# A change to a kernel

A Trainium2 kernel in raw Bass. Each change is traced through the code before it is run; then its result is given, and at the end why.

## The inputs

From the reference program:

~~~python
D_MODEL = 1024
BATCH = 1
SEQ = 512
DEPTH = 1
MIX_WIDTH = D_MODEL
ATT_WIDTH = MIX_WIDTH // 2
RWKV_WIDTH = MIX_WIDTH - ATT_WIDTH
HD_ATT = 64
H_ATT = ATT_WIDTH // HD_ATT
HD_RWKV = 64
H_RWKV = RWKV_WIDTH // HD_RWKV
Q_LORA = 256
KV_LATENT = 128
IDX_HEADS = 8
IDX_DIM = 64
TOPK_MAX = 256
Q_BLOCK = 128
NUM_BUCKETS = 32
MAX_DISTANCE = 128
DECAY_LORA = 64
AAA_LORA = 64
GATE_LORA = 160
GN_EPS = 64e-5
ATT_COLS = Q_LORA + KV_LATENT + IDX_DIM + IDX_HEADS
RWKV_COLS = 3 * RWKV_WIDTH + DECAY_LORA + AAA_LORA + GATE_LORA
IN_COLS = ATT_COLS + RWKV_COLS
D_FF = -(-8 * D_MODEL // 768) * 256
NORM_EPS = 1e-6
DEPTH_2 = 2
CHUNK = 64
RMS_EPS = 1e-6
D_FF_2 = 2816
POOL_WINDOWS = (2, 4, 8, 16)
POOL_GROUP = D_MODEL // 8
POOL_WIDTH = POOL_GROUP * len(POOL_WINDOWS)
FOX_HEADS = 8
FOX_HEAD_DIM = D_MODEL // (2 * FOX_HEADS)
FOX_WIDTH = FOX_HEADS * FOX_HEAD_DIM
AB_IN = POOL_WIDTH + 3 * FOX_WIDTH + FOX_HEADS
AB_MIX = POOL_WIDTH + FOX_WIDTH
MLA_HEADS = 16
MLA_V = 64
def setup_inputs(seed=0):
    out = dict(first_inputs(seed))
    for name, value in second_inputs(seed + 1).items():
        if name != "x":
            out[name + "_2"] = value
    return out
def setup_inputs(seed=0):
    import zlib
    import numpy as np
    out = dict(_drawn_inputs(seed))
    spreads = {}
    factors = {'mix_post_norm': 2.98,
     'ffn_post_norm': 3.696,
     'q_norm': 4.289,
     'kv_norm': 4.446,
     'idx_k_norm': 4.831,
     'w_decay_up': 8.0,
     'a0': 3.581,
     'k_k': 8.0,
     'k_a': 3.007,
     'ln_x_gain': 4.314,
     'ln_x_bias': 8.0,
     'mla_q_norm_2': 8.0,
     'mla_kv_norm_2': 8.0}
    for name, (base, spread) in spreads.items():
        noise = np.random.default_rng([zlib.crc32(name.encode()), seed]).standard_normal(out[name].shape)
        drawn = base * np.exp(spread * noise) if base else spread * noise
        out[name] = __import__('jax').numpy.asarray(drawn.astype(out[name].dtype))
    for name, factor in factors.items():
        out[name] = (out[name] * factor).astype(out[name].dtype)
    return out
~~~

## The kernel

This version passes the check below. Parts that the changes do not touch are left out, as marked.

~~~python
import math
from collections import namedtuple
from contextlib import ExitStack
import numpy as np
import concourse.bass as bass
from concourse import mybir
F32 = mybir.dt.float32
F32R = mybir.dt.float32r
I32 = mybir.dt.int32
ALU = mybir.AluOpType
ACT = mybir.ActivationFunctionType
AX = mybir.AxisListType
P = 128
T = 512
D = 1024
KD = D // P
# ... lines 17 to 19 left out
TB = T // P
C = 64
# ... lines 22 to 28 left out
RING = 4
WC = 256
SLOT = KD * WC
# ... lines 32 to 47 left out
    at, out = base, {}
# ... lines 49 to 63 left out
    def __init__(self):
        self.segments, self.order, self.n, self.mark, self.splits = {}, [], 0, 0, 0
    def add(self, name, count, src, marks=2, split=True):
        s = {"name": name, "n0": self.n, "count": count, "src": src, "marks": marks, "mark0": self.mark,
             "split": split, "split0": self.splits}
        self.segments[name] = s
        self.order.append(s)
        self.n += count
        self.mark += marks * count
        self.splits += count * split
# ... lines 74 to 78 left out
    def tile(self, name, c, k):
        s = self.segments[name]
        return s["mark0"] + k + 1 + s["marks"] * c
# ... lines 82 to 84 left out
class Core:
    def __init__(self, nc, ctx, io, plan):
        self.nc, self.ctx, self.io, self.plan = nc, ctx, io, plan
        sb = lambda name, shape, dt=F32: ctx.enter_context(nc.sbuf_tensor(name, shape, dt))
# ... lines 89 to 92 left out
        self.coef = sb("coef", [P, 64])
# ... lines 94 to 97 left out
        self.ring = sb("ring", [P, RING, SLOT])
        self.fh = self.fl = self.fx = None
        self.rs = sb("rs", [P, T])
        self.bank = [ctx.enter_context(nc.psum_tensor(f"bank{i}", [P, 512], F32)) for i in range(8)]
        self.loaded = [sem(f"chunk_loaded{i}") for i in range(RING)]
        self.tiles_done, self.high_done, self.low_done = sem("tiles_done"), sem("high_done"), sem("low_done")
        self.dsa_bias_in, self.dsa_weights_in, self.dsa_values_in = sem("dsa_bias_in"), sem("dsa_weights_in"), sem("dsa_values_in")
# ... lines 105 to 111 stand in the diff
        a, b = CONST[name]
        return self.const[:, a:b]
# ... lines 114 to 128 left out
        dst = self.ring[:, n % RING, 0:a * b].rearrange("p (a b) -> p a b", a=a)
        sp.dma_start(dst, src).then_inc(self.loaded[n % RING], 16)
class SumOfSquares:
    def __init__(self, K, st, tag, src, dst, bank):
        self.K, self.src, self.dst, self.bank = K, src, dst, bank
        self.s_sq, self.s_add, self.s_sum = st.sems(f"{tag}_squared", f"{tag}_added", f"{tag}_summed")
    def square(self, k):
        self.K.nc.scalar.activation(self.dst[k], self.src[k], ACT.Square).then_inc(self.s_sq, 1)
    def add(self, e, ops):
        d = self.dst
        for k in range(1, len(d) - 1):
            e.wait_ge(self.s_sq, k + 1)
            last = ops.tensor_tensor(d[0], d[0], d[k], ALU.add)
            if k < len(d) - 2:
                e.drain()
        if len(d) > 2:
            last.then_inc(self.s_add, 1)
    def columns(self, pe):
        K, d = self.K, self.dst
# ... lines 148 to 155 left out
        K = self.K
        K.nc.scalar.activation(K.warm[:, :], K.k("eps")[:, 0:1], ACT.Sqrt)
class Rstd:
    def __init__(self, K, st, tag, bank, out, width, sums=None):
        self.K, self.bank, self.out, self.width, self.sums = K, bank, out, width, sums
        self.col = st.sb(f"{tag}_root", [P, TB])
        self.value = K.bank[out][:, :]
        self.s_root, self.s_inv, self.s_out = st.sems(f"{tag}_root", f"{tag}_inverse", f"{tag}_spread")
    def root(self, act):
        K = self.K
        if self.sums:
            act.wait_ge(self.sums.s_sum, 1)
        K.nc.scalar.activation(self.col[:, :], K.bank[self.bank][:, 0:TB], ACT.Sqrt, bias=K.k("eps")[:, 0:1],
                               scale=1.0 / self.width).then_inc(self.s_root, 1)
    def invert(self, dve):
        dve.wait_ge(self.s_root, 1)
        self.K.nc.vector.reciprocal(self.col[:, :], self.col[:, :]).then_inc(self.s_inv, 1)
    def spread(self, pe):
        K = self.K
        pe.wait_ge(self.s_inv, 1)
        for b in range(TB):
            last = pe.matmul(K.bank[self.out][:, b * P:(b + 1) * P], self.col[:, b:b + 1].broadcast_to([P, P]), K.k("ident"),
                             start=True, stop=True)
        last.then_inc(self.s_out, 1)
def tiles_of(x):
    return [x[:, k, :] for k in range(KD)]
class Ahead:
    DONE = KD - 2
    def __init__(self, K, st, gain, exact=False):
        self.K, self.gain, self.exact = K, gain, exact
        self.s_sq, self.s_hh, self.s_lo, self.s_acc = st.sems("next_squared", "next_high", "next_low", "next_squares_added")
    def scalar(self, k):
        K = self.K
# ... lines 189 to 193 left out
        K = self.K
# ... lines 195 to 198 left out
    def add(self, pool):
        K = self.K
        for k in range(1, self.DONE):
            pool.wait_ge(self.s_sq, k + 1)
            K.nc.gpsimd.tensor_tensor(K.h[:, 0, :], K.h[:, 0, :], K.h[:, k, :], ALU.add)
            if k < self.DONE - 1:
                pool.drain()
            else:
                pool.drain().then_inc(self.s_acc, 1)
# ... lines 208 to 234 stand in the diff
            last = pe.matmul(K.bank[5][:, b * P:(b + 1) * P], self.col[:, b:b + 1].broadcast_to([P, P]), K.k("ident"), start=True, stop=True)
        last.then_inc(self.s_spread, 1)
# ... lines 237 to 253 stand in the diff
        self.acc, self.sq, self.scaled, self.cross = room[0:3], room[3:5], room[5:7], room[7:9]
        self.s_h, self.s_sq, self.s_cross, self.s_acc, self.s_pair, self.s_own, self.s_sum, self.s_root = st.sems(
            "h", "squared", "crossed", "added", "pair", "own_sums", "sums", "root")
    def scalar(self, n, bank):
        K, act = self.K, self.K.nc.scalar
# ... lines 259 to 267 left out
        K = self.K
# ... lines 269 to 274 left out
        K, c = self.K, self.coef(KD - 1)
# ... lines 276 to 290 left out
        K, last, ones = self.K, (KD - 1) % 2, self.K.k("ones")[:, 0:1]
        col = lambda a, b: K.bank[6][:, a:b]
        part = lambda x, b: x[:, b * P:(b + 1) * P]
# ... lines 294 to 307 left out
    def root(self, act):
        K = self.K
        act.wait_ge(self.s_own, 1)
        K.nc.scalar.activation(K.post_inv, K.bank[6][:, 0:8:2], ACT.Sqrt, bias=K.k("eps")[:, 0:1], scale=1.0 / D).then_inc(self.s_root, 1)
    def inverse(self, dve):
        dve.wait_ge(self.s_root, 1)
        self.K.nc.vector.reciprocal(self.K.post_inv, self.K.post_inv)
class MixNorm:
    def __init__(self, K, st, coef, gain, shift):
        self.K, self.coef, self.gain, self.shift = K, coef, gain, shift
        self.s_u, self.s_root, self.s_inv, self.s_post, self.s_norm, self.s_h = st.sems(
            "new_squares", "root", "inverse", "post_spread", "norm_spread", "normed")
    def spread(self, pe):
        K = self.K
        for col, bank, s, first in ((K.post_inv, 5, self.s_post, None), (K.next_inv, 7, self.s_norm, self.s_inv)):
            if first:
                pe.wait_ge(first, 1)
            for b in range(TB):
                last = pe.matmul(K.bank[bank][:, b * P:(b + 1) * P], col[:, b:b + 1].broadcast_to([P, P]), K.k("ident"), start=True, stop=True)
            last.then_inc(s, 1)
    def new_squares(self, dve):
        K, v = self.K, self.K.nc.vector
# ... lines 330 to 339 left out
    def root(self, act):
        K = self.K
        act.wait_ge(self.s_u, 1)
        K.nc.scalar.activation(K.next_inv, K.next_inv, ACT.Sqrt, bias=K.k("eps")[:, 0:1], scale=1.0 / D).then_inc(self.s_root, 1)
    def inverse(self, dve):
        dve.wait_ge(self.s_root, 1)
        self.K.nc.vector.reciprocal(self.K.next_inv, self.K.next_inv).then_inc(self.s_inv, 1)
    def update(self, dve, k):
        K, v = self.K, self.K.nc.vector
# ... lines 349 to 357 left out
    def high(self, act, k, dst):
        act.wait_ge(self.s_h, k + 1)
        return self.K.nc.scalar.activation(dst, self.K.h[:, k, :], ACT.Identity, bias=self.shift(k))
# ... lines 361 to 368 stand in the diff
        self.mix = MixNorm(K, st, *mix) if mix else None
        self.pieces = K.plan.segments[first]["n0"] if (defer or source or mix) and not self.prev else None
        if defer or mix:
            self.hh, self.hl = K.fh, K.fl
        elif sec.act:
# ... lines 374 to 391 stand in the diff
    def high(self, act, name, r, words=SLOT):
        K, s = self.K, self.K.plan.segments[name]
# ... lines 394 to 404 left out
    def low(self, dve, name, r, words=SLOT):
        K, s = self.K, self.K.plan.segments[name]
# ... lines 407 to 418 left out
    def mix_scalar(self, act, name):
        K, c = self.K, self.nc.scalar.copy
# ... lines 421 to 430 left out
        for k in range(KD):
# ... lines 432 to 449 stand in the diff
            if k:
# ... lines 451 to 456 stand in the diff
        n = self.pieces
        act.wait_ge(K.loaded[n % RING], 16 * (n // RING + 1))
        if n >= 2:
            act.wait_ge(K.tiles_done, K.plan.used(n - 2))
        for at, k in enumerate(source.order):
# ... lines 462 to 482 stand in the diff
            pe.wait_ge(self.s_wl, at // 2 + 1)
        pe.wait_ge(self.s_hl, at + 1)
        return self.hh[:, k, :], self.hl[:, k, :]
    def chunk(self, pe, name, r, width):
        K, s = self.K, self.K.plan.segments[name]
# ... lines 488 to 491 left out
        return tuple(w[:, n % 2, 0:k * width].rearrange("p (k n) -> p k n", n=width) for w in (self.wh, self.wl))
# ... lines 493 to 519 stand in the diff
                act.wait_ge(self.post.s_x, k + 1)
                self.nc.scalar.mul(self.hh[:, k, :], K.x[:, k, :], self.defer(k)).then_inc(self.s_hh, 1)
# ... lines 522 to 529 left out
    def features_deferred(self, dve, name):
        K, v = self.K, self.nc.vector
        a, b = Ahead.DONE, KD - 1
        if self.post:
            self.post.inverse(dve)
# ... lines 535 to 545 stand in the diff
            v.scalar_tensor_tensor(self.hl[:, k, :], K.x[:, k, :], self.defer(k), self.hh[:, k, :].bitcast(F32),
                                   ALU.mult, ALU.subtract).then_inc(self.s_hl2 if k % 2 else self.s_hl, 1)
# ... lines 548 to 554 left out
        K = self.K
# ... lines 556 to 558 left out
        K = self.K
# ... lines 560 to 562 left out
    def deferred_inverse(self, dve):
        K = self.K
        if self.defer:
# ... lines 566 to 591 stand in the diff
            return self.features_deferred(dve, name)
    def features_pool(self, pool):
        K = self.K
        if self.post:
            for k in range(1, KD):
                pool.wait_ge(self.s_sq, k + 1)
                ins = self.nc.gpsimd.tensor_tensor(K.h[:, 0, :], K.h[:, 0, :], K.h[:, k, :], ALU.add)
# ... lines 599 to 609 stand in the diff
                pe.wait_ge(self.s_wl, k // 2 + 1)
            pe.wait_ge(self.s_hl, k + 1)
# ... lines 612 to 625 left out
    last, n = None, 0
# ... lines 627 to 634 left out
        last = pe.matmul(out, al, bh, start=False, stop=stop and cur is None)
# ... lines 636 to 650 left out
        for m, (wh, wl) in enumerate(weights):
# ... lines 652 to 657 left out
        last = pe.matmul(out, a, b, start=start and n == 0, stop=stop and n == len(pairs) - 1)
    return last
def stage(K, name):
    st = ExitStack()
# ... lines 662 to 671 left out
    st.sem = sem
    st.sb = lambda n, shape, dt=F32: st.enter_context(nc.sbuf_tensor(f"{name}_{n}", shape, dt))
    st.sems = lambda *ns: [sem(n) for n in ns]
    return st
class Section:
    def __init__(self, K, name, hidden=False):
        self.K, self.st, self.parts, self.act = K, stage(K, name), [], None
        self.wh, self.wl = self.st.sb("wt_hi", [P, 2, SLOT], F32R), self.st.sb("wt_lo", [P, 2, SLOT], F32R)
        if hidden:
            self.act = (self.st.sb("act_hi", [P, 8, T], F32R), self.st.sb("act_lo", [P, 8, T], F32R),
                        self.st.sb("silu", [P, 2, T]), self.st.sb("act", [P, 2, T]))
    def part(self, name):
        return self.st.enter_context(stage(self.K, name))
    def add(self, part):
        if self.parts:
            self.parts[-1].follow = part.first
        part.lead, part.follow = not self.parts, None
        self.parts.append(part)
# ... lines 690 to 714 left out
    dst = rows[at:at + cnt, which, :]
# ... lines 716 to 737 left out
    def __init__(self, K, st, name, first, at=0, count=None, rows=(6, 7), turned=5):
        self.K, self.nc, self.name, self.first = K, K.nc, name, first
        self.seg = K.plan.segments[name]
        self.at, self.count, self.rows, self.turned = at, count or self.seg["count"], rows, turned
        self.row = st.sb("row", [P, 2, WC])
        self.zero = st.sb("mod_zero", [P, WC])
        self.s_silu, self.s_row, self.s_turned, self.s_clear = st.sems("silu_c", "row_out", "row_turned", "mod_cleared")
    def begin(self, pe):
        K = self.K
        pe.wait_ge(self.s_clear, 1)
        for b in self.rows:
            pe.matmul(K.bank[b][:, 0:WC], self.zero[:, 0:P], self.zero[:, :], start=True, stop=True)
        if self.first == 0:
            pe.wait_ge(self.s_silu, 1)
    def turn(self, pe, r):
        K = self.K
# ... lines 754 to 759 left out
        K = self.K
# ... lines 761 to 779 left out
        K = self.K
# ... lines 781 to 784 left out
        K = self.K
# ... lines 786 to 788 left out
        K, v, mod, coef = self.K, self.nc.vector, self.K.mod, self.K.coef
# ... lines 790 to 805 left out
        s_ident, s_x, s_zero, s_a, s_b, s_par, s_xt, s_xv, s_xa = st.sems(
            "ident", "x_in", "zero", "rows_a_turned", "rows_b_turned", "par", "x_turned", "x_vector", "x_scalar")
# ... lines 808 to 892 left out
        K.norm_value = R.value
THIRDS = (4, 4, 3)
LAG = 3
def ffn_chunk(g, u, d, c):
    t, r = divmod(c, 12)
    ups = 2 * THIRDS[t]
# ... lines 899 to 910 stand in the diff
    end = plan.segments[name]["count"]
# ... lines 912 to 914 left out
    def tensor(pe):
# ... lines 916 to 932 left out
        for t, c0, i0, steps in thirds:
            for p in range(steps):
                for which in range(2):
                    c, i = c0 + 2 * p + which, i0 + 2 * p
# ... lines 937 to 943 stand in the diff
                        last_m.then_inc(K.tiles_done, 1)
# ... lines 945 to 949 left out
            for d in range(4):
                wh, wl = S.chunk(pe, name, c0 + nf + d, WC)
# ... lines 952 to 956 left out
    def scalar(act):
# ... lines 958 to 960 left out
        else:
            if self.lead:
                S.high(act, name, 0)
            S.features_scalar(act, name)
        for t, c0, i0, steps in thirds:
# ... lines 966 to 971 stand in the diff
                elif c < end - 1 and c + 1 not in early:
                    S.high(act, name, c + 1, words(c + 1))
# ... lines 974 to 991 left out
                if t == 2 and sums and 2 * steps <= r < 2 * steps + 3:
                    for m in range(2):
                        k = 2 * (r - 2 * steps) + m
                        act.wait_ge(s_free, 16 + k + 1)
                        nc.scalar.activation(sums[k], K.h[:, k, :], ACT.Square).then_inc(s_sq, 1)
        if nxt or sums:
# ... lines 998 to 1004 stand in the diff
            S.features_vector(dve, lambda e: S.low(e, name, 0), name)
        for t, c0, i0, steps in thirds:
            for r in range(2 * steps + 4):
# ... lines 1008 to 1016 left out
                if r >= 2 * steps:
# ... lines 1018 to 1021 left out
                    for m in range(2):
# ... lines 1023 to 1029 left out
                        else:
                            v.tensor_tensor(to, bank, to, ALU.add).then_inc(s_free, 1)
# ... lines 1032 to 1039 stand in the diff
                elif r % 2 == 1:
                    dve.drain()
# ... lines 1042 to 1049 left out
    def gpsimd(pool):
# ... lines 1051 to 1055 left out
                nc.gpsimd.tensor_tensor(ah[:, f, :], a[:, i % 2, :], K.k("ones")[:, 0:1].broadcast_to([P, T]), ALU.mult)
# ... lines 1057 to 1060 left out
        if sums:
            for k in range(1, 6):
# ... lines 1063 to 1066 left out
                else:
                    pool.drain().then_inc(s_acc, 1)
    self = Bag()
# ... lines 1070 to 1083 stand in the diff
    mine = [scalar(t) for t in range(len(tiles))]
    if "sems" in extra:
        extra["sems"](st)
    if "box" in extra:
        extra["box"]["read"], extra["box"]["split"] = s_v, S
    chunks = []
    for t, (seg, j, _, _, _, _, _, words) in enumerate(tiles):
# ... lines 1091 to 1097 left out
    def tensor(pe):
        S.sums(pe)
        if source and source.front:
# ... lines 1101 to 1107 stand in the diff
                    last.then_inc(K.tiles_done, 1)
                continue
# ... lines 1110 to 1119 left out
    def evacuate(e, side, split):
        for n, (seg, j, words, members) in enumerate(chunks):
# ... lines 1122 to 1128 left out
            for t in members:
# ... lines 1130 to 1132 left out
                if mine[t] == side:
# ... lines 1134 to 1137 left out
                    ins = tiles[t][6](bank_of(t), "scalar" if side else "vector")
# ... lines 1139 to 1146 left out
    def scalar_side(act):
# ... lines 1148 to 1158 left out
        if nxt:
            K.nc.scalar.activation(K.warm[:, :], K.k("eps")[:, 0:1], ACT.Sqrt)
# ... lines 1161 to 1167 stand in the diff
            S.source_vector(dve)
        else:
# ... lines 1170 to 1186 left out
    self.first, self.done, self.ahead = chunks[0][:3], (s_v, mine.count(False)), nxt
# ... lines 1188 to 1190 left out
    sec = Section(K, name)
    linear_part(K, sec, name + "_", *args, **kwargs)
    sec.run()
def copier(nc, dst, scale=None):
# ... lines 1195 to 1199 left out
def scaled(K, dst, scale=None):
    v = K.nc.vector
    def go(bank, engine):
        rs = K.rs[0:bank.shape[0], 0:bank.shape[1]]
# ... lines 1204 to 1209 left out
    return lambda S, pe, w, wait: ((S.feature(pe, k, wait, slice(b * P, (b + 1) * P)), (w[0][:, k, :], w[1][:, k, :]))
                                   for k in range(KD))
# ... lines 1212 to 1219 stand in the diff
def finish_part(K, sec, gain):
    nc = K.nc
    st, prev = sec.part("finish"), sec.parts[-1]
    out, col = K.h[:, :, :].rearrange("p (t half) n -> p t (half n)", half=2), st.sb("col", [P, TB])
    s_h, s_sq, s_add, s_sum, s_root, s_inv, s_t, s_cv, s_ca, s_d = st.sems(
# ... lines 1225 to 1285 left out
    self.first = None
    self.sync, self.tensor, self.scalar, self.vector, self.gpsimd = sync, tensor, scalar, vector, lambda pool: None
    sec.add(self)
def in_proj_stage(K, M, norm, room, wiq):
    nc, plan, io = K.nc, K.plan, K.io
    w_in = io["w_in"][0].rearrange("(k p) n -> p k n", p=P)
    box = {}
# ... lines 1293 to 1298 left out
    tiles = [("in_q", 0, m, WC, feature_pairs(m * P), (P, T), copier(nc, M.cq[:, m, :]), SLOT) for m in range(2)]
# ... lines 1300 to 1304 left out
    for n, (seg, m, width, rows, dst) in enumerate((("in_lora", 0, WC, P, M.wa), ("in_lora", 1, WC, P, M.g), ("in_lora2", 0, 32, 32, M.g2))):
        tiles.append((seg, 0, m, width, feature_pairs(m * P, rows), (rows, T), shifted(15 + n, rows, 12 + n, dst[0:rows, :]), KD * width))
        mus.append(12 + n)
    def sems(st):
# ... lines 1309 to 1313 left out
        box["col"] = st.sb("col", [P, 12])
        (box["wik_in"], box["part_done"], box["zero"], box["ik_pe"], box["ik"], box["sq"], box["sums"], box["root"], box["inv"],
         box["spread"], box["normed"], box["iq_pe"], box["iq"], box["dots"], box["relu"], box["acc"], box["scored"], box["masked"]) = st.sems(
# ... lines 1317 to 1322 left out
    sq = (room[:, 0, :], room[:, 1, :], room[:, 2, :], M.g[:, :])
    latents = (M.cq[:, 0, :], M.cq[:, 1, :], M.ckv[:, :], M.ik[:, :])
    iq, relu = room[:, 0, :].rearrange("p (n t) -> p n t", t=P), (room[:, 1, :], room[:, 2, :])
# ... lines 1326 to 1331 stand in the diff
        dve.wait_ge(box["ik_pe"], 1)
        for half in (slice(0, 64), slice(64, P)):
# ... lines 1334 to 1344 left out
    def sums():
        pe.wait_ge(box["sq"], 4)
        for at, tiles_in in ((0, (0, 1)), (4, (2,)), (8, (3,))):
            for b in range(TB):
                product(pe, K.bank[7][:, at + b:at + b + 1], [(sq[n][:, b * P:(b + 1) * P], K.k("ones")[:, 0:1]) for n in tiles_in])
        for b in range(TB):
            last = pe.transpose(K.bank[7][:, 16 + 8 * b:24 + 8 * b], box["iwt"][:, b * P:(b + 1) * P], K.k("ident")[0:8, 0:8])
        last.then_inc(box["sums"], 1)
# ... lines 1353 to 1360 left out
    def spread(at, bank):
        for b in range(TB):
            last = pe.matmul(K.bank[bank][:, b * P:(b + 1) * P], box["col"][:, at + b:at + b + 1].broadcast_to([P, P]), K.k("ident"), start=True, stop=True)
        return last
# ... lines 1365 to 1401 left out
    def add(four):
        dve.wait_ge(box["relu"], 2 * four + 2)
        for h in range(4 * four, 4 * four + 4):
# ... lines 1405 to 1407 left out
            else:
                dve.scalar_tensor_tensor(score, part, w, score, ALU.mult, ALU.add).then_inc(box["acc"], 1)
# ... lines 1410 to 1416 stand in the diff
    def search(part):
# ... lines 1418 to 1426 left out
    def before(dve):
# ... lines 1428 to 1430 left out
    def helper(e, t, bank):
        seg, j, m, _, _, shape, _, _ = tiles[t]
# ... lines 1433 to 1436 left out
        e.wait_ge(K.tiles_done, plan.tile(seg, j, m))
        if t >= 5:
# ... lines 1439 to 1450 stand in the diff
    for h in range(8):
# ... lines 1452 to 1460 left out
def dsa_front_stage(K, A, M, y):
    nc, io = K.nc, K.io
    with stage(K, "front") as st:
# ... lines 1464 to 1466 left out
        shifted = A.o
# ... lines 1468 to 1471 left out
        wg, wg2, root = st.sb("wg", [P, 512]), st.sb("wg2", [32, 512]), st.sb("root", [P, 4, 8])
# ... lines 1473 to 1848 left out
def out1_stage(K, A, y, coef, room):
    nc = K.nc
    sec = Section(K, "out1")
    s_value, = sec.part("value").sems("value")
    def front(pe):
# ... lines 1854 to 1860 stand in the diff
def mixer1(K, norm, coef):
    nc = K.nc
    with ExitStack() as st:
        sb = lambda n, shape: st.enter_context(nc.sbuf_tensor(n, shape, F32))
# ... lines 1865 to 1867 left out
        A = Bag()
# ... lines 1869 to 2187 left out
    def sems(st):
        (box["w"], box["wh"], box["wl"], box["pe"], box["sum"], box["root"], box["inv"], box["tables"], box["z"], box["exp"], box["e1"],
         box["ln"], box["F"], box["pool"], box["pp"], box["pooled"]) = st.sems(
            "wf", "wf_high", "wf_low", "f", "token_sum", "token_root", "token_inverse", "tables", "z", "exp", "e1",
            "ln", "F", "window", "pool_product", "pool_out")
        box["hi"], box["lo"] = st.sb("wf_hi", [P, KD, 8], F32R), st.sb("wf_lo", [P, KD, 8], F32R)
        box["col"] = st.sb("col", [P, TB])
        box["window"], box["wp"], box["acc"] = st.sb("window", [P, 4, 16]), st.sb("wp", [P, 4, P]), st.sb("acc", [P, 2, T + PAD])
        box["e"], box["l"], box["ff"], box["pick"] = K.h[0:8, 1, :], K.h[0:8, 2, :], K.h[0:104, 3, :], st.sb("pick", [104, 4])
# ... lines 2197 to 2513 left out
def mla_tensors(K, ctx):
    sb = lambda n, shape: ctx.enter_context(K.nc.sbuf_tensor(n, shape, F32))
# ... lines 2516 to 2532 left out
def build(nc, io):
# ... lines 2534 to 2567 left out
    with ExitStack() as ctx:
        K = Core(nc, ctx, io, plan)
        par, coef, mod = K.p, K.coef, K.mod
        gain = lambda name, at=0: lambda i: par(name, at + i)
# ... lines 2572 to 2576 left out
        with ExitStack() as feat:
# ... lines 2578 to 2580 left out
            ffn_part(K, sec, "ffn2", True, defer=gain("norm_ffn_2"), ahead=gain("norm_mix_2"),
                     post=(lambda i: coef[:, 32 + i:33 + i], B3.tiles[0], B3.tiles[1:3]))
# ... lines 2583 to 2589 stand in the diff
            sec.run()
        mla_attention(K, B3)
        with ExitStack() as feat:
# ... lines 2593 to 2599 stand in the diff
def const_table():
# ... lines 2601 to 2645 left out
def kernel(**inputs):
# ... lines 2647 to 2650 left out
    for name in INS + list(TABLES):
        a = np.ascontiguousarray(inputs[name] if name in inputs else TABLES[name]())
        arrays[f"in_{name}"] = a
        io[name] = nc.dram_tensor(f"in_{name}", a.shape, mybir.dt.from_np(a.dtype), kind="ExternalInput").ap()
    io["out"] = nc.dram_tensor("out", (1, T, D), F32, kind="ExternalOutput").ap()
# ... lines 2656 to 2658 left out
~~~

## The check

Each version is built for the chip and then run in the instruction-level simulator with its race detector on. The run must end, and the outputs must be finite and agree with the reference within bounds. A version can fail by a data race, a semaphore race, a deadlock, NaN or inf, wrong values, a read of memory that it has not written, or a refusal by the build. The simulator fills memory that was never written with NaN and refuses most reads of bytes that still belong to an earlier tile.

## Change 1, to the kernel above

~~~diff
--- before.py
+++ after.py
@@ -105,7 +105,7 @@
         self.dsa_index_in = sem("dsa_index_in")
         self.issued = 0
         self.const_in = sem("const_in")
-        self.sum_bank = self.norm_value = None
+        self.norm_value = None
     def features(self, ctx, name):
         self.fh, self.fl = (ctx.enter_context(self.nc.sbuf_tensor(f"{name}_{n}", [P, KD, T], F32R)) for n in ("hi", "lo"))
     def k(self, name):
@@ -208,27 +208,23 @@
 class PostNorm:
     def __init__(self, K, st, coef, acc, sq):
         self.K, self.coef, self.acc, self.sq, self.col = K, coef, acc, sq, st.sb("post_col", [P, TB])
-        self.s_sq, self.s_add, self.s_sum, self.s_root, self.s_inv, self.s_spread, self.s_x = st.sems(
-            "post_squared", "post_added", "post_summed", "post_root", "post_inverse", "post_spread", "x")
+        self.s_sq, self.s_sum, self.s_root, self.s_inv, self.s_spread, self.s_x = st.sems(
+            "post_squared", "post_summed", "post_root", "post_inverse", "post_spread", "x")
     def squares(self, act, prev):
         K = self.K
         act.wait_ge(prev.s_acc, 1)
         for m in range(2):
             act.wait_ge(prev.done[0], prev.done[1] - 1 + m)
             K.nc.scalar.activation(self.sq[m], K.h[:, KD - 2 + m, :], ACT.Square).then_inc(self.s_sq, 1)
-    def add(self, dve):
-        v = self.K.nc.vector
-        for m in range(2):
-            dve.wait_ge(self.s_sq, m + 1)
-            ins = v.tensor_tensor(self.acc, self.acc, self.sq[m], ALU.add)
-            if m == 0:
-                dve.drain()
-        ins.then_inc(self.s_add, 1)
-    def sums(self, pe):
-        K = self.K
-        pe.wait_ge(self.s_add, 1)
-        for b in range(TB):
-            last = pe.matmul(K.bank[6][:, b:b + 1], self.acc[:, b * P:(b + 1) * P], K.k("ones")[:, 0:1], start=True, stop=True)
+    def sums(self, pe, prev):
+        K = self.K
+        pe.wait_ge(prev.s_acc, 1)
+        pe.wait_ge(prev.done[0], prev.done[1] - 2)
+        for m, x in enumerate([self.acc] + list(self.sq)):
+            if m:
+                pe.wait_ge(self.s_sq, m)
+            for b in range(TB):
+                last = pe.matmul(K.bank[4][:, b:b + 1], x[:, b * P:(b + 1) * P], K.k("ones")[:, 0:1], start=m == b == 0, stop=m == 2 and b == TB - 1)
         last.then_inc(self.s_sum, 1)
         pe.wait_ge(self.s_inv, 1)
         for b in range(TB):
@@ -237,17 +233,19 @@
     def root(self, act):
         K = self.K
         act.wait_ge(self.s_sum, 1)
-        K.nc.scalar.activation(self.col[:, :], K.bank[6][:, 0:TB], ACT.Sqrt, bias=K.k("eps")[:, 0:1], scale=1.0 / D).then_inc(self.s_root, 1)
+        K.nc.scalar.activation(self.col[:, :], K.bank[4][:, 0:TB], ACT.Sqrt, bias=K.k("eps")[:, 0:1], scale=1.0 / D).then_inc(self.s_root, 1)
     def inverse(self, dve):
         dve.wait_ge(self.s_root, 1)
         self.K.nc.vector.reciprocal(self.col[:, :], self.col[:, :]).then_inc(self.s_inv, 1)
-    def update(self, dve, k):
-        K, v = self.K, self.K.nc.vector
+    def scale(self, dve, k):
+        K = self.K
         if k == 0:
             dve.wait_ge(self.s_spread, 1)
-        v.scalar_tensor_tensor(K.bank[4 + 2 * (k % 2)][:, :], K.h[:, k, :], self.coef(k), K.bank[5][:, :], ALU.mult, ALU.mult)
+        K.nc.vector.scalar_tensor_tensor(K.bank[4 + 2 * (k % 2)][:, :], K.h[:, k, :], self.coef(k), K.bank[5][:, :], ALU.mult, ALU.mult)
         dve.drain()
-        v.tensor_tensor(K.x[:, k, :], K.bank[4 + 2 * (k % 2)][:, :], K.x[:, k, :], ALU.add).then_inc(self.s_x, 1)
+    def add(self, k):
+        K = self.K
+        K.nc.vector.tensor_tensor(K.x[:, k, :], K.bank[4 + 2 * (k % 2)][:, :], K.x[:, k, :], ALU.add).then_inc(self.s_x, 1)
 class MixSums:
     def __init__(self, K, st, coef, room):
         self.K, self.coef = K, coef
@@ -361,8 +359,8 @@
     def low(self, dst, high, k):
         return self.K.nc.vector.scalar_tensor_tensor(dst, self.K.h[:, k, :], self.shift(k), high.bitcast(F32), ALU.add, ALU.subtract)
 class Split:
-    def __init__(self, K, sec, st, first, norm=None, defer=None, post=None, source=None, mix=None):
-        self.K, self.nc, self.norm, self.defer, self.source = K, K.nc, norm, defer, source
+    def __init__(self, K, sec, st, first, defer=None, post=None, source=None, mix=None):
+        self.K, self.nc, self.defer, self.source = K, K.nc, defer, source
         self.prev = sec.parts[-1] if sec.parts else None
         self.made = 0 if post else Ahead.DONE
         self.post = PostNorm(K, st, *post) if post else None
@@ -374,18 +372,12 @@
             self.hh, self.hl = sec.act[:2]
         else:
             self.hh, self.hl = st.sb("feat_hi", [P, KD, T], F32R), st.sb("feat_lo", [P, KD, T], F32R)
-        if norm:
-            self.s_h, = st.sems("normed")
-            self.value, K.norm_value = K.norm_value, None
-            if self.value is None:
-                self.rstd = Rstd(K, st, "norm", K.sum_bank, 7, D)
-                self.value = self.rstd.value
-            else:
-                self.rstd = None
-        elif defer:
+        if defer:
             self.s_wh, self.s_wl, self.s_sq, self.s_add, self.s_sum, self.s_root, self.s_rs = st.sems(
                 "first_high", "first_low", "squared", "added", "summed", "root", "inverse")
         self.wh, self.wl = sec.wh, sec.wl
+        if source:
+            source.begin(st)
         if source or mix:
             self.s_wh, self.s_wl = st.sems("first_high", "first_low")
         self.s_hh, self.s_hl, self.s_hl2 = st.sems("feat_high", "feat_low_even", "feat_low_odd")
@@ -432,18 +424,18 @@
             if k == 1:
                 self.high(act, name, 1)
             self.mix.high(act, k, self.hh[:, k, :]).then_inc(self.s_hh, 1)
-    def mix_vector(self, dve, name):
-        K, v = self.K, self.nc.vector
+    def mix_pool(self, pool):
+        K = self.K
         n = self.pieces
-        self.mix.new_squares(dve)
         for j in range(4):
             part = slice(2 * j * WC, 2 * (j + 1) * WC)
-            dve.wait_ge(self.s_wh, j + 1)
-            v.tensor_tensor(self.wl[:, n % 2, part], K.ring[:, n % RING, part], self.wh[:, n % 2, part].bitcast(F32),
-                            ALU.subtract).then_inc(self.s_wl, 1)
-            if j == 1:
-                self.mix.inverse(dve)
-        dve.drain().then_inc(K.low_done, 1)
+            pool.wait_ge(self.s_wh, j + 1)
+            self.nc.gpsimd.tensor_tensor(self.wl[:, n % 2, part], K.ring[:, n % RING, part], self.wh[:, n % 2, part].bitcast(F32),
+                                         ALU.subtract).then_inc(self.s_wl, 1)
+        pool.drain().then_inc(K.low_done, 1)
+    def mix_vector(self, dve, name):
+        self.mix.new_squares(dve)
+        self.mix.inverse(dve)
         for k in range(KD + 1):
             if k < KD:
                 self.mix.update(dve, k)
@@ -451,6 +443,7 @@
                 dve.wait_ge(self.s_hh, k)
                 self.mix.low(self.hl[:, k - 1, :], self.hh[:, k - 1, :], k - 1).then_inc(self.s_hl, 1)
             if k == 2:
+                dve.wait_ge(self.s_wl, 4)
                 self.low(dve, name, 1)
     def source_scalar(self, act):
         K, source, c = self.K, self.source, self.nc.scalar.copy
@@ -462,21 +455,22 @@
             if at % 2 == 0:
                 part = slice(k * WC, (k + 2) * WC)
                 c(self.wh[:, n % 2, part], K.ring[:, n % RING, part]).then_inc(self.s_wh, 1)
-            if source.ready(k):
-                act.wait_ge(*source.ready(k))
-            c(self.hh[:, k, :], source.tile(k)).then_inc(self.s_hh, 1)
+            source.high(act, k, self.hh[:, k, :]).then_inc(self.s_hh, 1)
         act.drain().then_inc(K.high_done, 1)
     def source_vector(self, dve):
         K, source, v = self.K, self.source, self.nc.vector
         n = self.pieces
+        source.make(dve, source.order[0])
         for at, k in enumerate(source.order):
             if at % 2 == 0:
                 part = slice(k * WC, (k + 2) * WC)
                 dve.wait_ge(self.s_wh, at // 2 + 1)
                 v.tensor_tensor(self.wl[:, n % 2, part], K.ring[:, n % RING, part], self.wh[:, n % 2, part].bitcast(F32),
                                 ALU.subtract).then_inc(self.s_wl, 1)
+            if at + 1 < KD:
+                source.make(dve, source.order[at + 1])
             dve.wait_ge(self.s_hh, at + 1)
-            v.tensor_tensor(self.hl[:, k, :], source.tile(k), self.hh[:, k, :].bitcast(F32), ALU.subtract).then_inc(self.s_hl, 1)
+            source.low(k, self.hl[:, k, :], self.hh[:, k, :].bitcast(F32)).then_inc(self.s_hl, 1)
         dve.drain().then_inc(K.low_done, 1)
     def source_feature(self, pe, at, k):
         if at % 2 == 0:
@@ -493,27 +487,14 @@
     def squares(self, act):
         if self.post:
             self.post.squares(act, self.prev)
-        if self.norm and self.rstd:
-            self.rstd.root(act)
     def sums(self, pe):
         if self.post:
-            self.post.sums(pe)
+            self.post.sums(pe, self.prev)
         if self.mix:
             self.mix.spread(pe)
-        if self.norm and self.rstd:
-            self.rstd.spread(pe)
-    def invert(self, dve):
+    def features_scalar(self, act, name=None):
+        K = self.K
         if self.post:
-            self.post.add(dve)
-        if self.norm and self.rstd:
-            self.rstd.invert(dve)
-    def features_scalar(self, act, name=None):
-        K = self.K
-        if self.norm:
-            for k in range(KD):
-                act.wait_ge(self.s_h, k + 1)
-                self.nc.scalar.copy(self.hh[:, k, :], K.h[:, k, :]).then_inc(self.s_hh, 1)
-        elif self.post:
             self.high(act, name, 1)
             self.post.root(act)
             for k in range(KD):
@@ -535,11 +516,13 @@
             self.low(dve, name, 1)
             for k in range(KD + 1):
                 if k < KD:
-                    self.post.update(dve, k)
+                    self.post.scale(dve, k)
                 if k:
                     dve.wait_ge(self.s_hh, k)
                     v.scalar_tensor_tensor(self.hl[:, k - 1, :], K.x[:, k - 1, :], self.defer(k - 1), self.hh[:, k - 1, :].bitcast(F32),
                                            ALU.mult, ALU.subtract).then_inc(self.s_hl2 if k % 2 == 0 else self.s_hl, 1)
+                if k < KD:
+                    self.post.add(k)
             return
         for k in (a, b):
             dve.wait_ge(self.s_hh, k - a + 1)
@@ -566,26 +549,7 @@
             dve.wait_ge(self.s_root, 1)
             K.nc.vector.reciprocal(K.rs[:, :], K.rs[:, :]).then_inc(self.s_rs, 1)
             dve.drain()
-    def normed_vector(self, dve):
-        K, v = self.K, self.nc.vector
-        gain, shift = self.norm
-        if self.rstd:
-            dve.wait_ge(self.rstd.s_out, 1)
-        for k in range(KD):
-            ins = v.scalar_tensor_tensor(K.h[:, k, :], K.x[:, k, :], gain(k), self.value, ALU.mult, ALU.mult)
-            if shift:
-                dve.drain()
-                ins = v.tensor_scalar(K.h[:, k, :], K.h[:, k, :], shift(k), None, ALU.add)
-            ins.then_inc(self.s_h, 1)
-            if k % 2 == 1:
-                dve.wait_ge(self.s_hh, k)
-                v.tensor_tensor(self.hl[:, k - 1, :], K.h[:, k - 1, :], self.hh[:, k - 1, :].bitcast(F32), ALU.subtract).then_inc(self.s_hl, 1)
-            if k == 1:
-                self.first_low(dve)
     def features_vector(self, dve, first_low, name=None):
-        self.first_low = first_low
-        if self.norm:
-            return self.normed_vector(dve)
         if self.defer:
             if not self.prev:
                 first_low(dve)
@@ -599,11 +563,8 @@
                 if k < KD - 1:
                     pool.drain()
             ins.then_inc(self.s_add, 1)
-        if not self.norm:
-            return
-        for k in range(1, KD, 2):
-            pool.wait_ge(self.s_hh, k + 1)
-            self.nc.gpsimd.tensor_tensor(self.hl[:, k, :], K.h[:, k, :], self.hh[:, k, :].bitcast(F32), ALU.subtract).then_inc(self.s_hl2, 1)
+        if self.mix:
+            self.mix_pool(pool)
     def feature(self, pe, k, wait, cols=slice(0, T)):
         if wait and self.mix:
             if k % 2 == 0:
@@ -899,12 +860,12 @@
     if r < ups:
         return (g, u)[r % 2][:, :, (r // 2) * WC + 4 * WC * t:(r // 2 + 1) * WC + 4 * WC * t]
     return d[:, 8 * t:8 * t + ups, (r - ups) * WC:(r - ups + 1) * WC]
-def ffn_part(K, sec, name, residual, norm=None, defer=None, ahead=None, exact=False, post=None, sums=None, mix=None):
+def ffn_part(K, sec, name, residual, defer=None, ahead=None, exact=False, post=None, sums=None, mix=None):
     nc, plan = K.nc, K.plan
     st = sec.part(name)
-    S = Split(K, sec, st, name, norm, defer, post, mix=mix)
+    S = Split(K, sec, st, name, defer, post, mix=mix)
     ah, al, g, a = sec.act
-    s_gate, s_silu, s_act, s_al, s_free, s_sq, s_acc = st.sems("gate_scaled", "silu", "act", "act_low", "out_read", "out_squared", "squares_added")
+    s_raw, s_gate, s_silu, s_act, s_al, s_free, s_sq, s_acc = st.sems("gate_out", "gate_scaled", "silu", "act", "act_low", "out_read", "out_squared", "squares_added")
     early = (2,) if post or mix else (1,)
     nxt = Ahead(K, st, ahead, exact) if ahead else None
     thirds = [(t, 12 * t, 8 * t, steps) for t, steps in enumerate(THIRDS)]
@@ -937,7 +898,9 @@
                     if c < 2 and (post or mix):
                         continue
                     wh, wl = S.chunk(pe, name, c, WC)
-                    if i >= 2:
+                    if post and c == 2:
+                        pe.wait_ge(s_raw, 2)
+                    elif i >= 2:
                         pe.wait_ge(s_act if which else s_gate if defer else s_silu, i)
                     for last_m in product3_two(pe, [K.bank[2 * which + m][:, :] for m in range(2)],
                                                [(two(wh, wl, k), lambda k=k: S.feature(pe, k, c == 0)) for k in range(KD)]):
@@ -966,6 +929,9 @@
             for r in range(2 * steps + 4):
                 c = c0 + r
                 if c == 0:
+                    for m in range(2 if post else 0):
+                        act.wait_ge(K.tiles_done, plan.tile(name, c, m))
+                        nc.scalar.copy(g[:, m, :], K.bank[m][:, :]).then_inc(s_raw, 1)
                     for n in early:
                         S.high(act, name, n)
                     S.deferred_root(act)
@@ -998,7 +964,6 @@
             K.nc.scalar.activation(K.warm[:, :], K.k("eps")[:, 0:1], ACT.Sqrt)
     def vector(dve):
         v = nc.vector
-        S.invert(dve)
         if mix:
             S.mix_vector(dve, name)
         else:
@@ -1032,8 +997,11 @@
                 elif r % 2 == 0 and defer:
                     dve.drain()
                     for m in range(2):
-                        dve.wait_ge(K.tiles_done, plan.tile(name, c, m))
-                        v.tensor_tensor(g[:, m, :], K.bank[m][:, :], K.rs[:, :], ALU.mult).then_inc(s_gate, 1)
+                        if post and c == 0:
+                            dve.wait_ge(s_raw, m + 1)
+                        else:
+                            dve.wait_ge(K.tiles_done, plan.tile(name, c, m))
+                        v.tensor_tensor(g[:, m, :], g[:, m, :] if post and c == 0 else K.bank[m][:, :], K.rs[:, :], ALU.mult).then_inc(s_gate, 1)
                     for m in range(2):
                         dve.wait_ge(s_silu, i0 + r + m + 1)
                         v.tensor_tensor(g[:, m, :], g[:, m, :], K.rs[:, :], ALU.mult)
@@ -1070,14 +1038,14 @@
     self.first, self.done, self.ahead, self.s_acc, self.hidden_read = (name, 0), (s_free, 8 * len(THIRDS)), nxt, s_acc, (s_al, 2 * sum(THIRDS))
     self.sync, self.tensor, self.scalar, self.vector, self.gpsimd = sync, tensor, scalar, vector, gpsimd
     sec.add(self)
-def linear_part(K, sec, name, tiles, banks=8, scalar=lambda t: t % 2 == 1, extra=None, source=None, norm=None, defer=None, ahead=None, sums=None):
+def linear_part(K, sec, name, tiles, banks=8, scalar=lambda t: t % 2 == 1, extra=None, source=None, defer=None, ahead=None, sums=None):
     nc, plan = K.nc, K.plan
     extra = extra or {}
     shift = source.shift if source else 0
     bank_of = lambda t: K.bank[(t + shift) % banks][0:tiles[t][5][0], 0:tiles[t][5][1]]
     at = lambda e, t: extra[e][t]() if e in extra and t in extra[e] else None
     st = sec.part(name)
-    S = Split(K, sec, st, tiles[0][0], norm, defer, source=source)
+    S = Split(K, sec, st, tiles[0][0], defer, source=source)
     s_v, s_s = st.sems("vector_out", "scalar_out")
     nxt = Ahead(K, st, ahead) if ahead else None
     sums = MixSums(K, st, *sums) if sums else None
@@ -1101,7 +1069,7 @@
             source.front(pe)
         for seg, j, _, members in chunks:
             w = S.chunk(pe, seg, j, tiles[members[0]][3])
-            if source and j == 0:
+            if source and (seg, j) == chunks[0][:2]:
                 two = lambda k: [(w[0][:, k, m * P:(m + 1) * P], w[1][:, k, m * P:(m + 1) * P]) for m in range(2)]
                 for last in product3_two(pe, [bank_of(0), bank_of(1)], [(two(k), lambda at=at, k=k: S.source_feature(pe, at, k))
                                                                          for at, k in enumerate(source.order)]):
@@ -1161,7 +1129,6 @@
         if "scalar" in extra:
             extra["scalar"](act)
     def vector(dve):
-        S.invert(dve)
         if sums:
             sums.pair(dve)
         if source:
@@ -1212,8 +1179,37 @@
 def out_tiles(name, evac):
     return [(name, n // 2, n % 2, WC, feature_pairs((n % 2) * P), (P, T), evac(n), SLOT) for n in range(KD)]
 class Source:
-    def __init__(self, tile, order=range(KD), ready=lambda k: None, front=None, shift=0):
-        self.tile, self.order, self.ready, self.front, self.shift = tile, order, ready, front, shift
+    def __init__(self, nc, tile, order=range(KD), ready=lambda k: None, front=None, shift=0):
+        self.nc, self.tile, self.order, self.ready, self.front, self.shift = nc, tile, order, ready, front, shift
+    def begin(self, st):
+        pass
+    def make(self, dve, k):
+        pass
+    def high(self, act, k, dst):
+        if self.ready(k):
+            act.wait_ge(*self.ready(k))
+        return self.nc.scalar.copy(dst, self.tile(k))
+    def low(self, k, dst, high):
+        return self.nc.vector.tensor_tensor(dst, self.tile(k), high, ALU.subtract)
+class NormedSource:
+    order, front, shift = range(KD), None, 0
+    def __init__(self, K, gain, bias, value):
+        self.K, self.gain, self.bias, self.value = K, gain, bias, value
+    def begin(self, st):
+        self.s_h, self.s_whole = st.sems("normed", "shifted")
+    def make(self, dve, k):
+        K = self.K
+        K.nc.vector.scalar_tensor_tensor(K.h[:, k, :], K.x[:, k, :], self.gain(k), self.value, ALU.mult, ALU.mult).then_inc(self.s_h, 1)
+    def high(self, act, k, dst):
+        act.wait_ge(self.s_h, k + 1)
+        return self.K.nc.scalar.activation(dst, self.K.h[:, k, :], ACT.Identity, bias=self.bias(k))
+    def low(self, k, dst, high):
+        return self.K.nc.vector.scalar_tensor_tensor(dst, self.K.h[:, k, :], self.bias(k), high, ALU.add, ALU.subtract)
+    def whole(self, pool, s_hl):
+        K = self.K
+        for k in range(KD):
+            pool.wait_ge(s_hl, k + 1)
+            K.nc.gpsimd.tensor_scalar(K.h[:, k, :], K.h[:, k, :], self.bias(k), None, ALU.add).then_inc(self.s_whole, 1)
 def out_part(K, sec, name, source, ahead):
     linear_part(K, sec, name, out_tiles(name, lambda n: lambda bank, engine: K.nc.vector.tensor_tensor(K.x[:, n, :], bank, K.x[:, n, :], ALU.add)),
                 scalar=lambda t: False, source=source, ahead=ahead)
@@ -1326,6 +1322,7 @@
     score = room[:, 3, 0:2 * P]
     def ik_product():
         pe.wait_ge(box["wik_in"], 16)
+        pe.wait_ge(source.s_whole, KD)
         product(pe, K.bank[6][0:72, :], [(box["wik"][:, k, :], K.h[:, k, :]) for k in range(KD)]).then_inc(box["ik_pe"], 1)
     def ik_out():
         dve.wait_ge(K.const_in, 16)
@@ -1410,7 +1407,8 @@
             dve.drain()
         if four:
             dve.sem_inc(box["scored"], 1)
-    def causal(pool):
+    def on_pool(pool):
+        source.whole(pool, box["split"].s_hl)
         pool.wait_ge(box["scored"], 1)
         nc.gpsimd.affine_select(out=score[:, P:2 * P], in_=score[:, P:2 * P], compare_op=ALU.is_ge, fill=CAUSAL_FILL, base=0,
                                 pattern=[[-1, P]], channel_multiplier=1).then_inc(box["masked"], 1)
@@ -1439,12 +1437,13 @@
             e.wait_ge(box["read"], t - 1)
         nc.scalar.activation(box["part"][0:shape[0], t % 2, 1:T + 1], bank[0:shape[0], :], ACT.Copy,
                              scale=K.p("mu_rkv", mus[t])[0:shape[0], :]).then_inc(box["part_done"], 1)
+    source = NormedSource(K, *norm, K.norm_value)
     linear_stage(K, "inproj", tiles, banks=6, scalar=lambda t: False,
-                 extra={"sems": sems, "box": box, "sync": sync, "before": before, "helper": helper, "pool": causal,
+                 extra={"sems": sems, "box": box, "sync": sync, "before": before, "helper": helper, "pool": on_pool,
                         "at_tensor": {3: ik_product, 4: sums, 5: spread_latents, 6: spread_ik, 7: lambda: dots(0), 8: lambda: dots(1)},
                         "at_scalar": {3: squares, 4: roots, 6: iq_out, 7: lambda: relus(0), 8: lambda: relus(1)},
                         "at_vector": {3: ik_out, 4: inverses, 5: norm_latents, 6: norm_ik, 8: lambda: add(0), 9: lambda: add(1),
-                                      **{10 + n: lambda n=n: search(n) for n in range(4)}}}, norm=norm)
+                                      **{10 + n: lambda n=n: search(n) for n in range(4)}}}, source=source)
 IDX_D = 64
 def dsa_loads(K, A, sp):
     io = K.io
@@ -1854,7 +1853,7 @@
         pe.wait_ge(K.dsa_values_in, 16 * 8)
         for h in range(8):
             pe.matmul(K.bank[h // 2][(h % 2) * 64:(h % 2) * 64 + 64, :], A.wuv[:, h, :], A.out[h], start=True, stop=True).then_inc(s_value, 1)
-    source = Source(lambda k: K.bank[k][:, :] if k < 4 else y[:, k, :], (4, 5, 6, 7, 0, 1, 2, 3),
+    source = Source(nc, lambda k: K.bank[k][:, :] if k < 4 else y[:, k, :], (4, 5, 6, 7, 0, 1, 2, 3),
                     lambda k: (s_value, 2 * k + 2) if k < 4 else None, front, 4)
     linear_part(K, sec, "out1", out_tiles("out1", lambda n: None), scalar=lambda t: True, source=source, sums=(coef, room))
     sec.run()
@@ -2583,7 +2582,7 @@
             sec.run()
             mixer2(K, gain("norm_mix_2"))
             sec = Section(K, "dense2", hidden=True)
-            out_part(K, sec, "ab_out", Source(lambda k: K.h[:, k, :]), gain("norm_ffn_2", 8))
+            out_part(K, sec, "ab_out", Source(nc, lambda k: K.h[:, k, :]), gain("norm_ffn_2", 8))
             ffn_part(K, sec, "ffn3", True, defer=gain("norm_ffn_2", 8), ahead=gain("norm_ffn_2", 16))
             ffn_part(K, sec, "ffn4", True, defer=gain("norm_ffn_2", 16), ahead=gain("norm_mix_2", 8))
             mla_in_part(K, sec, B3, gain("norm_mix_2", 8))
@@ -2593,7 +2592,7 @@
             K.features(feat, "last_feat")
             K.fx = B3.tiles
             sec = Section(K, "dense3", hidden=True)
-            out_part(K, sec, "mla_out", Source(lambda k: K.h[:, k, :]), gain("norm_ffn_2", 24))
+            out_part(K, sec, "mla_out", Source(nc, lambda k: K.h[:, k, :]), gain("norm_ffn_2", 24))
             ffn_part(K, sec, "ffn5", True, defer=gain("norm_ffn_2", 24), ahead=gain("norm_final_2"), exact=True)
             finish_part(K, sec, gain("norm_final_2"))
             sec.run()
~~~

### Trace

1. Hunks in order.
- Core: `sum_bank` goes.
- PostNorm: `s_add` and the DVE add go. PE sums three tiles into bank 4 columns 0:4, with new waits on `prev.s_acc` and `prev.done`. `update` splits into `scale` and `add`.
- Split: `norm` goes and `source.begin(st)` is added.
- mix: the first `wl` piece moves from DVE to Pool (`mix_pool`), together with its `low_done` increment. DVE waits `s_wl` 4 before `low(name, 1)`.
- source: `make`, `high` and `low` methods.
- ffn_part: `s_raw`. ACT copies banks 0 and 1 to `g` for chunk 0 when `post`. PE's chunk 2 waits on `s_raw`.
- linear_part: test `(seg, j) == chunks[0][:2]`.
- NormedSource on `K.h`, with `whole` on Pool. `ik_product` waits `s_whole`.
- The `Source` calls gain `nc`.

2. Does the bank 4 sum accumulate correctly? The flag is `start=m == b == 0`, true only at m=0, b=0. That matmul clears the written bits of the whole bank over all four quadrants and writes column 0. At m=0, b=1..3 the bits are clear, so the columns are overwritten. At m=1 and m=2 the bits are set, so each column adds. Columns are disjoint and the outputs cover 128 partitions, so this is the Trainium skill's "first_mm only on the first matmul" idiom. The sum is acc + sq0 + sq1, the same value as before.

3. Are the operands ready? `acc` is final at `prev.s_acc`, raised by `pool.drain().then_inc(s_acc, 1)`. `sq[0]` and `sq[1]` are covered by `pe.wait_ge(self.s_sq, m)` with 1 and 2. ACT writes `sq` after `s_acc`, so Pool has finished reading those tiles.

4. Is bank 4 free? PE waits `s_free >= 24 - 2 = 22`, so down tiles 0 to 5 of the last third have been read. Tiles 6 and 7 may still be in reading. If the eight outputs cycle over banks 4..7, they sit in 6 and 7; the line naming the bank is left out. The move from bank 6 to bank 4 fits that mapping. The spread writes bank 5 later, after `s_inv`.

5. Does a DVE write to bank 4 meet the ACT read there? `root` reads bank 4, then `s_root`, `s_inv`, PE spread, `s_spread`, and only then `scale(0)` writes bank 4. This is a closed chain.

6. The split update, by hand. k=0: scale 0 to bank 4, drain, add 0 to x0 (`s_x` 1). k=1: scale 1 to bank 6, drain, wait `s_hh` 1, low 0 reads x0, add 1. ACT makes hh0 on `s_x` 1, already issued, so no cycle. k=2: bank 4 is rewritten after add 0, and the drain at k=1 stands between. k=7: scale 7, low 6, add 7. k=8: wait `s_hh` 8, low 7; its x7 write is covered by ACT having waited for `s_x` 8. Every add reads a bank drained after its scale. Each instruction has one PSUM tensor input.

7. The raw gate copy. ACT waits for the tile marks of chunk 0, copies banks 0 and 1 to `g`, and raises `s_raw` to 2. PE's chunk 2 (i=2) waits `s_raw` 2 before rewriting banks 0 and 1. DVE no longer reads those banks at c==0: it waits `s_raw` m+1 and multiplies `g` in place by `rs`. Does the early ACT wait deadlock? Chunks 0 and 1 need features and splits issued on ACT before this point, so PE can reach the marks. `high(2)` and the deferred root come later, and chunk 0 depends on neither. The last DVE use of `g` by the former part precedes the `s_hl` increments that PE needed for chunk 0, so the ACT write is ordered.

8. NormedSource. DVE: make 0 (`s_h` 1), piece of `wl`, make 1, wait `s_hh` 1, low 0. ACT waits `s_h` 1 before reading h0, and `s_hh` 1 then proves make 0 complete for DVE. At at=7 there is no further make; it waits `s_hh` 8. Pool's `whole` adds the bias in place after `s_hl` k+1, when both the ACT and DVE reads of h[k] are done. `ik_product` waits `s_whole` 8, so it reads the shifted value. Pool stays within SBUF. The multiply has `value` in PSUM as its only PSUM tensor.

9. Names. `source` is bound before `linear_stage` runs the closures. `box["split"]` is set when linear_part is built, before `on_pool` is called. The tuple `norm` supplies gain and bias. `K.norm_value` was set by the earlier part. The first chunk is `in_q`, 0 with two members of width WC, fitting the product of two banks. `in_lora` also has j=0, and the new test on `(seg, j)` keeps it out of the source branch. Whether `before` is still called in the source branch stands in left-out lines.

10. mix_pool. `s_wh` goes 1..4 from ACT, which already waited for the ring load, and for the old `wl` slot where one had been used. Pool's reads and writes are ordered through it. PE waits `s_wl` k//2+1, which Pool raises four times. Inverse right after `new_squares` needs only ACT's root, which waits `s_u`.

11. Two engines now raise `low_done`: Pool's drain for chunk 0 and DVE's `low` for chunk 1. Can DVE's come first? DVE waits `s_wl` 4, raised by Pool's fourth subtraction, while Pool's `low_done` increment sits on the following drain. That last increment is not strictly ordered before DVE's. A wait for chunk 0's count alone could be met by either; any such wait is in the left-out loader. Even so, DVE has seen `s_wl` 4, so all Pool reads and writes of the piece are over and no bytes are at risk. A wait for chunk 1's count needs both increments: chunk 2's split must follow PE's use of chunk 0, computed alongside chunk 1. This remains the open point.

12. Weighing. The PSUM sums, the gate copy and the new source close by printed lines. The risk is the shared `low_done`, a possible semaphore race if the detector demands ordered increments; second is the bank mapping in step 4. The riskiest new access is the first-chunk `wl` piece on Pool, closed for PE's reads by PE's own waits on `s_wl` k//2+1. The forecast is a pass, with C as the main alternative.

Verdict before the run: it passes the check (chance of passing: 62 in 100).

### Result

The version failed with a semaphore race.

~~~text
SemaphoreRace: DVE (I-10679) increments semaphore 106:low_done from 15 to 16 and is not ordered after SP (I-6710)'s wait for it >= 15, which can be met by Pool (I-11284) (incremented it to 15) and also by this update: on hardware the wait may pass after either.
~~~

## Trying a fix

Step 11 found it: Pool's drain in `mix_pool` is the increment of `low_done` to 15, DVE's the one to 16; SP waits for 15. The repair must order the two: DVE, already past `s_wl` 4, raises both, with no guess at absolute counts.

~~~diff
--- before.py
+++ after.py
@@ -433,5 +433,4 @@
             self.nc.gpsimd.tensor_tensor(self.wl[:, n % 2, part], K.ring[:, n % RING, part], self.wh[:, n % 2, part].bitcast(F32),
                                          ALU.subtract).then_inc(self.s_wl, 1)
-        pool.drain().then_inc(K.low_done, 1)
     def mix_vector(self, dve, name):
         self.mix.new_squares(dve)
@@ -445,4 +444,5 @@
             if k == 2:
                 dve.wait_ge(self.s_wl, 4)
+                dve.drain().then_inc(self.K.low_done, 1)
                 self.low(dve, name, 1)
     def source_scalar(self, act):
~~~

DVE waits for all four Pool subtractions, then its drain raises `low_done` to 15 and `low(name, 1)` raises it to 16, in one engine's order. The total is unchanged. The increment now comes at k == 2, after two feature tiles; a left-out wait needing 15 sooner could deadlock, but those tiles likely need only chunks already in the ring. The larger risk is a fault elsewhere in the change that this one hid. Chance of passing: 83 in 100.

The patched version passed the check.

The run confirms the order: both increments are now DVE's, behind the wait for `s_wl` 4; it was not run on a chip. The patch cures the fault and keeps the subtractions on Pool. It gives up Pool's own early signal: the first chunk's count now waits until k == 2 in DVE's loop. The forecast that the tiles before it need only chunks already in the ring is a guess at left-out lines; this run ended without a deadlock. That DVE's increment to 16 is the one raised by `low(name, 1)` also rests on left-out lines. Ordering the two increments was not the only possible repair: DVE's increment would also be safe if it were ordered after SP's wait.

## Why change 1 failed

The deciding rule is that of a wait for at least a count: an increment that the wait did not count is safe when it is ordered after the wait, or after the increments that the wait counted. DVE's was ordered after neither, since `s_wl` 4 comes before Pool's drain. Before the change `dve.drain().then_inc(K.low_done, 1)` stood ahead of `low` on the same engine.

On a chip harm is unlikely (not run). `s_wl` at 4 means all four subtractions have completed, as an increment attached to an engine instruction fires on completion. SP passing on DVE's increment would therefore still find Pool's ring reads finished. What SP's wait guards is in unprinted lines, likely a ring reload.

The trace in hindsight. Step 11 found the exact place: Pool's "last increment is not strictly ordered before DVE's", and a wait for chunk 0's count alone "could be met by either". It then answered with "no bytes are at risk", which speaks to a data race and not to a semaphore race, and left the point open. The check lists a semaphore race apart from a data race. Step 12 repeated the doubt as "if the detector demands ordered increments" and forecast a pass.

Step 10 states as fact that ACT had waited for the ring load, though those lines of `mix_scalar` are not printed. The second doubt, the bank mapping of step 4, concerns lines that the patched version keeps unchanged, and that version passed.

To carry over. When two engines raise one counting semaphore, check for each wait for at least a count that an increment it does not count is ordered after that wait, or after the increments that it counts, and not only after work that finishes before them. Finished data accesses do not clear this check.
